# A change to a kernel

A Trainium2 kernel in Tile. Each change is traced through the code before it is run; then its result is given, and at the end why.

## The inputs

From the reference program:

~~~python
D_MODEL = 1024
BATCH = 1
SEQ = 2048
DEPTH = 1
GDN_HEADS = 8
GDN_HEAD_DIM = 128
GDN_WIDTH = GDN_HEADS * GDN_HEAD_DIM
GDN_CONV = 4
CHUNK = 64
CONV_WIDTH = 1024
SHORT_CONV = 3
MIX_WIDTH = GDN_WIDTH + CONV_WIDTH
EPS = 1e-6
PROJ_SPLITS = (
    3 * GDN_WIDTH,
    GDN_WIDTH,
    GDN_HEADS,
    GDN_HEADS,
    CONV_WIDTH,
    CONV_WIDTH,
    CONV_WIDTH,
    CONV_WIDTH,
)
PROJ_WIDTH = sum(PROJ_SPLITS)
kernel_name = "hybrid_gdn_shortconv_block"
_drawn_inputs = setup_inputs
def setup_inputs(seed: int = 0) -> dict:
    key = jax.random.key(seed)
    ks = jax.random.split(key, 12)
    f32 = jnp.float32
    x = jax.random.normal(ks[0], (BATCH, SEQ, D_MODEL), f32)
    norm_in_w = 1.0 + 0.02 * jax.random.normal(ks[1], (DEPTH, D_MODEL), f32)
    w_in = jax.random.normal(ks[2], (DEPTH, D_MODEL, PROJ_WIDTH), f32) * D_MODEL ** -0.5
    conv_qkv_w = jax.random.normal(ks[3], (DEPTH, GDN_CONV, 3 * GDN_WIDTH), f32) * GDN_CONV ** -0.5
    A_log = jnp.log(jax.random.uniform(ks[4], (DEPTH, GDN_HEADS), f32, minval=1.0, maxval=16.0))
    dt = jnp.exp(jax.random.uniform(ks[5], (DEPTH, GDN_HEADS), f32,
                                    minval=math.log(1e-3), maxval=math.log(1e-1)))
    dt_bias = dt + jnp.log(-jnp.expm1(-dt))
    gdn_norm_w = 1.0 + 0.02 * jax.random.normal(ks[6], (DEPTH, GDN_HEAD_DIM), f32)
    conv_w = jax.random.normal(ks[7], (DEPTH, SHORT_CONV, CONV_WIDTH), f32) * SHORT_CONV ** -0.5
    conv_b = 0.01 * jax.random.normal(ks[8], (DEPTH, CONV_WIDTH), f32)
    w_out = jax.random.normal(ks[9], (DEPTH, MIX_WIDTH, D_MODEL), f32) * MIX_WIDTH ** -0.5
    final_norm_w = 1.0 + 0.02 * jax.random.normal(ks[10], (D_MODEL,), f32)
    return {"x": x, "norm_in_w": norm_in_w, "w_in": w_in, "conv_qkv_w": conv_qkv_w,
            "A_log": A_log, "dt_bias": dt_bias, "gdn_norm_w": gdn_norm_w,
            "conv_w": conv_w, "conv_b": conv_b, "w_out": w_out,
            "final_norm_w": final_norm_w}
def setup_inputs(seed=0):
    import zlib
    import numpy as np
    out = dict(_drawn_inputs(seed))
    spreads = {}
    factors = {'norm_in_w': 2.811, 'gdn_norm_w': 7.763, 'conv_b': 8.0, 'final_norm_w': 2.923}
    for name, (base, spread) in spreads.items():
        noise = np.random.default_rng([zlib.crc32(name.encode()), seed]).standard_normal(out[name].shape)
        drawn = base * np.exp(spread * noise) if base else spread * noise
        out[name] = jnp.asarray(drawn.astype(out[name].dtype))
    for name, factor in factors.items():
        out[name] = (out[name] * factor).astype(out[name].dtype)
    return out
~~~

## The kernel

This version passes the check below. Parts that the changes do not touch are left out, as marked.

~~~python
import math
from contextlib import ExitStack
import concourse.bass as bass
import concourse.tile as tile
from concourse import mybir
from concourse.masks import make_identity
from concourse._compat import with_exitstack
F32 = mybir.dt.float32
F32R = mybir.dt.float32r
F16 = mybir.dt.float16
BF16 = mybir.dt.bfloat16
I32 = mybir.dt.int32
AF = mybir.ActivationFunctionType
ALU = mybir.AluOpType
AX = mybir.AxisListType
P = 128
EPS = 1e-6
NT4 = 6
PSUM = bass.MemoryType.PSUM
# ... lines 20 to 28 stand in the diff
def is_ap(x):
    return hasattr(x, "tensor") and hasattr(x, "ap")
class Clock:
    def __init__(self):
        self.t = dict.fromkeys(ORDER, 0.0)
        self.dma = {"SP": 0.0, "ACT": 0.0}
        self.wr, self.rd, self.last = {}, {}, {}
        self.func = None
        self.n = 0
        self.rows = {}
    def box(self, ap):
        ten = ap.tensor
        name = ten.name
        row = self.rows.get(name)
        if row is None:
            row = 0
            if ap.space != DRAM:
                row = 1
                for n in list(ten.shape)[1:]:
                    row *= n
            self.rows[name] = row
        pat = list(ap.ap)
        off = ap.offset
        if row:
            p0, f0 = divmod(off, row)
            p1 = p0 + pat[0][1]
            pat = pat[1:]
        else:
            p0, p1, f0 = 0, 1, off
        f1 = f0 + 1
        for step, n in pat:
            f1 += abs(step) * (n - 1)
        return name, p0, p1, f0, f1
    @staticmethod
    def run_of(ap):
        run, rest = 1, list(ap.ap)
        if ap.space != DRAM:
            rest = rest[1:]
        for step, n in reversed(rest):
            if step == run:
# ... lines 69 to 79 left out
    def parts(self, a, k):
# ... lines 81 to 86 left out
        for key, v in k.items():
            if key == "accum_out":
# ... lines 89 to 105 left out
    def cost(self, eng, op, outs, ins, a, k):
# ... lines 107 to 122 left out
        if eng == "ACT":
# ... lines 124 to 127 left out
            if "accum_out" in k:
# ... lines 129 to 150 left out
    def emit(self, eng, op, a, k):
# ... lines 152 to 156 left out
        if op == "dma_start":
# ... lines 158 to 164 left out
            self.dma[eng] = max(self.dma[eng], start + 1.5) + n * size / (RATE[eng] * run / (run + 700)) + 0.1
# ... lines 166 to 203 left out
def hybrid_layer_kernel(ctx, tc, x, norm_in_w, w_in, conv_qkv_w, A_log, dt_bias, gdn_norm_w,
# ... lines 205 to 207 left out
    PE, ACT, DVE, POOL, SP = (Engine(clk, r, k) for r, k in zip(
        (nc.tensor, nc.scalar, nc.vector, nc.gpsimd, nc.sync), ORDER))
    T, D = x.shape[-2], x.shape[-1]
    H = A_log.shape[-1]
    G = conv_b.shape[-1] // P
    KD = D // P
    KT = KD // 2
# ... lines 215 to 217 left out
    CB = BLK // P
    KM = H + G
# ... lines 220 to 222 left out
    assert BLK == 512 and KT == 4 and T == 2 * HALF
# ... lines 224 to 231 left out
    colc = colb + G * P
    colh = colc + G * P
    colzc = colh + G * P
# ... lines 235 to 244 left out
    dram = ctx.enter_context(tc.tile_pool(name="dram", bufs=1, space=DRAM))
# ... lines 246 to 256 left out
    def spawn(gen, prio=2):
        seq[0] += 1
        tasks.append([prio, seq[0], 0.0, gen])
        tasks.sort(key=lambda t: (t[0], t[1]))
    def mark(*key):
        done.add(key)
        marks[0] += 1
    def step(t):
        before = clk.n, marks[0]
# ... lines 266 to 280 left out
    def idle(until=None):
# ... lines 282 to 284 left out
        if not wakes:
            raise RuntimeError(f"nothing left to wait for at {now()}: "
# ... lines 287 to 293 left out
    def need(*keys):
        while not all(k in done for k in keys):
            yield None
    def wait_for(*keys):
        stall(lambda: all(k in done for k in keys))
    def do(fn, *a, back=BACK, lead=None, **k):
        e = fn.eng
        lead = LEAD[e] if lead is None else lead
        while True:
            t = clk.ready(e, a, k)
            cur, q = now(), clk.t[e]
            late = t > (cur if lead < 0 else max(cur, q)) + lead
            if not late and q <= cur + back:
                break
            yield max(t - max(lead, 0.0) if late else 0.0, q - back, cur + 0.1)
        fn(*a, **k)
# ... lines 310 to 331 left out
            where[tag] = clk.last.get(name, 0.0)
            slots[kind].append(tag)
        marks[0] += 1
    def t4(name):
        tag = earliest("t4")
        t_ = tp.tile([P, HALF + 3], F32, tag=tag, name=name)
        where[t_.tensor.name] = "t4", tag
        return t_
    def room(n=1):
        while len(slots["t4"]) < n:
            yield None
    free4 = rel
    def either(n=512):
        return POOL if max(now(), clk.t["POOL"]) + 0.2 + 0.0026 * n <= \
            max(now(), clk.t["DVE"]) + 1.0 + 0.001 * n else DVE
    mixd = dram.tile([T // P, P, KM, P], F32, name="mixd")
    zd = dram.tile([2 * H, P, HALF], F32, name="zd")
    NR = 4
    QW = BLK // NR
    x1d = dram.tile([7, P, KT, NR, 2, QW], F16, name="x1d")
    x0d = dram.tile([7, P, KT, NR, 2, QW], F16, name="x0d")
    wod = [dram.tile([P, 2, D], F16, name=f"wod{k}") for k in range(KM)]
    once = hd.tile([P, NC, P], F32, tag="vp", name="once")
    rows_a, rows_b, mid = once[:, 0, :], once[:, 1, :], once[:, 2, :]
    xt0 = []
    for n in range(2 * CB):
        x2 = hd.tile([P, NC * P], F32, tag=("kq", "NA")[n // CB] + str(n // 2 % 2), name="x2", bufs=2)
        xt0.append(x2[:, 0:D])
    nexpA = const([P, H], "nexpA")
    dtb = const([P, H], "dtb")
    n1, n2, n3 = 4 * 3 * H, 3 * G, G
    for i in range(CB):
        SP.dma_start(xt0[i], xf[i * P:(i + 1) * P, :])
        if i == 0:
            SP.dma_start(rows_b[0:KD, :], norm_in_w[0].rearrange("(t c) -> t c", c=P))
            SP.dma_start(rows_b[KD:KD + 1, :], gdn_norm_w)
    plan, pairs = [], []
    def pair(kind, half, i):
        c = {"kq": (colk, colq), "vz": (colv, colz), "ca": (colc, colh), "cb": (colb, colzc)}[kind]
# ... lines 371 to 380 stand in the diff
            order.append((half, h))
            pair("kq", half, h)
            if grp == 0 and i == 0:
                plan.append(("gates", half, 0, None))
            n, m = PLAN[qt][i]
            for c in convs[:n]:
                pair(*c)
            pair("vz", half, h)
            for c in convs[n:n + m]:
                pair(*c)
            convs = convs[n + m:]
        QOF += [qt] * (len(pairs) - n0)
        for p in range(n0, len(pairs)):
            if half == 0:
                WID.append(len(prep))
                prep.append(p)
            else:
                WID.append(WID[pairs.index((0,) + pairs[p][1:])])
    NP = len(prep)
    NA_ = QOF.count(0)
    last_of = [len(QOF) - 1 - QOF[::-1].index(qt) for qt in range(4)]
    raws, ops = {}, {}
    cred.update(raw=2, rawb=2, G1=1, G2=1, G3=1, G4=1, G7=1)
    wsc = const([P, NP, 5], "wsc")
    WG = 2 * KT * P
    wcd = [dram.tile([P, 7 * WG], F16, name=f"wc{n}") for n in range(NP)]
    junk_sq = const([P, D], "junk_sq", BF16)
    def rtag(w):
        return "rawb" if w < NA_ and w % 2 else "raw"
    def fetch_one(p, j):
        raw = wst.tile([P, KD, P], F32, tag=rtag(p), name="raw", bufs=2)
        col = pairs[prep[p]][3][j]
        raws[p, j] = raw
        return raw, w_in_v[:, :, col:col + P]
    cred["raw"] -= 2
    for j in (1, 0):
        SP.dma_start(*fetch_one(0, j))
    mark("raw", 0)
    def fetcher():
        for p in range(1, NP):
            for j in (1, 0):
                yield from hold(rtag(p))
                raw, src = fetch_one(p, j)
                yield from do(SP.dma_start, raw, src)
# ... lines 425 to 434 left out
    after = const([P, P], "after")
# ... lines 436 to 461 left out
        yield from do(DVE.tensor_scalar, o, r, gain, None, op0=ALU.mult)
# ... lines 463 to 475 left out
        yield from do(DVE.tensor_reduce, m1, m, axis=AX.X, op=ALU.max)
# ... lines 477 to 506 left out
        DVE.tensor_copy(fold[:, a * 32:(a + 1) * 32], fold[:, 0:32])
    S_all = const([P, H, P], "S_all")
    Wt = [const([P, NC, P], f"Wt{i}") for i in range(1)]
    for w in Wt:
        POOL.memset(w, 0.0)
    Vt = const([P, NC, 64], "Vt")
    POOL.memset(Vt, 0.0)
    halo = const([P, 3 * H, 3], "halo")
    halo_c = const([P, G, 2], "halo_c")
    X11, X21, XT2, X22, XT1, XT4, XT3 = range(7)
    xop = [hp.tile([P, KT, NR, 2, QW], F16, tag=f"X{o}", name="xop") for o in range(7)]
    def split16(dst, src):
        src = src.rearrange("p (r w) -> p r w", r=NR)
        yield from do(ACT.activation, dst[:, :, 0], src, AF.Copy)
        yield from do(either().tensor_tensor, dst[:, :, 1], src, dst[:, :, 0], op=ALU.subtract)
    def norm_tile(xx, junk):
        ss = sm.tile([P, 1], F32, tag="s2", name="s2", bufs=4)
        yield from do(ACT.activation, junk, xx, AF.Square, accum_out=ss)
        yield from do(DVE.tensor_scalar, ss, ss, 1.0 / D, EPS, op0=ALU.mult, op1=ALU.add)
        rs = sm.tile([P, 1], F32, tag="rs", name="rs", bufs=4)
        yield from do(POOL.tensor_tensor, rs, ss, nhalf_pow[:, 0:1], op=ALU.pow)
        yield from do(DVE.tensor_scalar, xx, xx, rs, None, op0=ALU.mult)
    def sx_of(kt):
        return cols_x[:, kt:kt + 1]
    def first_x():
        junk = hd.tile([P, 2, D], BF16, tag="nb", name="junk")
        for i in range(CB):
            now_all(norm_tile(xt0[i], junk[:, i % 2]))
        for i in range(CB, 2 * CB):
            SP.dma_start(xt0[i], xf[i * P:(i + 1) * P, :])
        load_rows()
        keep = [t4("xf") for _ in range(4)]
        kept = lambda k: keep[k // 2][:, (k % 2) * BLK:(k % 2 + 1) * BLK]
        def trans(pt, k, b):
            for i in range(CB):
                yield from do(PE.transpose, pt[:, i * P:(i + 1) * P],
                              xt0[b * CB + i][:, k * P:(k + 1) * P], ident)
        def block0():
            for k in range(KD):
                pt = yield from acq("t")
                yield from trans(pt, k, 0)
                o = xop[X11 if k < KT else X21]
                yield from do(ACT.activation, kept(k), pt, AF.Copy, scale=sx_of(k))
                rel(pt)
                yield from split16(o[:, k % KT], kept(k))
                mark("x", 0, X11 if k < KT else X21, k % KT)
        def block1():
            for i in range(CB, 2 * CB):
                yield from norm_tile(xt0[i], junk[:, i % 2])
            for kt in range(KT):
                a = hd.tile([P, 2, BLK], F32, tag="E", name="xa", bufs=2)
                c = [hd.tile([P, BLK], F32, tag="kst", name="xc", bufs=4) for _ in range(2)]
                f11, f21, f22, t1, t2, t3 = kept(kt), kept(kt + KT), a[:, 0], a[:, 1], c[0], c[1]
                pt = yield from acq("t")
                yield from trans(pt, kt + KT, 1)
                yield from do(ACT.activation, f22, pt, AF.Copy, scale=sx_of(kt + KT))
                rel(pt)
                pt = yield from acq("t")
                yield from trans(pt, kt, 1)
                yield from do(DVE.scalar_tensor_tensor, t1, pt, sx_of(kt), f11,
                              op0=ALU.mult, op1=ALU.subtract)
                yield from do(DVE.scalar_tensor_tensor, t3, pt, sx_of(kt), f22,
                              op0=ALU.mult, op1=ALU.subtract)
                rel(pt)
                yield from do(either().tensor_tensor, t2, f22, t1, op=ALU.subtract)
                for o, f in ((XT2, t2), (X22, f22), (XT1, t1)):
                    yield from split16(xop[o][:, kt], f)
                    mark("x", 0, o, kt)
                yield from do(either().tensor_tensor, f21, f21, t2, op=ALU.subtract)
                for o, f in ((XT4, f21), (XT3, t3)):
                    yield from split16(xop[o][:, kt], f)
                    mark("x", 0, o, kt)
            for x_ in keep:
                free4(x_)
            mark("x0")
        spawn(block0(), 0)
        spawn(block1(), 1)
    def later_x():
        yield from need(("x0",), ("rows",))
        xs = [hd.tile([P, NC * P], F32, tag="kq1", name="x2", bufs=2) for _ in range(2)]
        ovs = []
        for _ in range(2):
            o16 = hd.tile([P, NC * P], F32, tag="NA1", name="o16", bufs=2)
            ovs.append(o16.bitcast(F16)[:, 0:14 * QW].rearrange("p (o s w) -> p o s w", o=7, s=2))
        for r in range(NR):
            for j in range(2):
                t0 = HALF + j * BLK + r * QW
                yield from do(SP.dma_start, xs[j], xf[t0:t0 + P, :], lead=0.0)
            for j in range(2):
                yield from norm_tile(xs[j], junk_sq)
            for kt in range(KT):
                a = hd.tile([P, 4, QW], F32, tag="osq", name="xa")
                c = hd.tile([P, 3, QW], F32, tag="on", name="xc")
                ov = ovs[kt % 2]
                f11, f21, f22, t1, t2, t3, t4_ = [a[:, i] for i in range(4)] + [c[:, i] for i in range(3)]
                pt = yield from acq("t")
                for n, (kk, j) in enumerate(((kt, 0), (kt + KT, 0), (kt + KT, 1), (kt, 1))):
                    yield from do(PE.transpose, pt[:, n * P:(n + 1) * P], xs[j][:, kk * P:(kk + 1) * P], ident)
                yield from do(ACT.activation, f11, pt[:, 0:P], AF.Copy, scale=sx_of(kt))
                yield from do(ACT.activation, a[:, 1:3].rearrange("p a b -> p (a b)"), pt[:, P:3 * P],
                              AF.Copy, scale=sx_of(kt + KT))
                yield from do(DVE.scalar_tensor_tensor, t1, pt[:, 3 * P:], sx_of(kt), f11,
                              op0=ALU.mult, op1=ALU.subtract)
                yield from do(DVE.scalar_tensor_tensor, t3, pt[:, 3 * P:], sx_of(kt), f22,
                              op0=ALU.mult, op1=ALU.subtract)
                rel(pt)
                yield from do(ACT.activation, ov[:, 0:4, 0], a, AF.Copy)
                yield from do(either(QW).tensor_tensor, t2, f22, t1, op=ALU.subtract)
                yield from do(either().tensor_tensor, ov[:, 0:4, 1], a, ov[:, 0:4, 0], op=ALU.subtract)
                yield from do(either(QW).tensor_tensor, t4_, f21, t2, op=ALU.subtract)
                yield from do(ACT.activation, ov[:, 4:7, 0], c, AF.Copy)
                yield from do(either(3 * QW).tensor_tensor, ov[:, 4:7, 1], c, ov[:, 4:7, 0], op=ALU.subtract)
                yield from do(SP.dma_start, x1d[:, :, kt, r].rearrange("o p s w -> p o (s w)"),
                              ov.rearrange("p o s w -> p o (s w)"), lead=-1.0)
        mark("x1d")
    STORED = (X11, X21, X22, XT1, XT2, XT3, XT4)
    def store_x():
        for i, o in enumerate(PRODUCTS):
            yield from need(("x0",), (8 + i, 0))
            yield from do(ACT.dma_start, x0d[o].rearrange("p k r s w -> p (k r s w)"),
                          xop[o].rearrange("p k r s w -> p (k r s w)"))
        mark("x0d")
    def reload_x():
        yield from need(("x0d",))
        for qt in range(1, 4):
            for o in PRODUCTS:
                yield from need(("free", qt - 1, o))
# ... lines 634 to 640 stand in the diff
    def hold(kind):
        while cred[kind] == 0:
            yield None
        cred[kind] -= 1
    held = {}
    def scales():
        for p in range(NP):
            if p >= NA_:
                yield from need(("go", p))
            yield from need(("raw", p))
            s2, inv1, rho = (wsc[:, p, j:j + 1] for j in (1, 2, 4))
# ... lines 652 to 661 stand in the diff
            yield from do(DVE.tensor_scalar, rho, s2, inv1, None, op0=ALU.mult)
            yield from do(DVE.tensor_scalar, wsc[:, p, 2:4], wsc[:, p, 2:4], isx, None, op0=ALU.mult)
            mark("s", p)
    def parts_of(p):
        r1, r2 = raws[p, 0], raws[p, 1]
        return r1[:, 0:KT], r1[:, KT:KD], r2[:, 0:KT], r2[:, KT:KD]
    def gtag(w, tag):
        if w < NA_:
            return tag
        return {"G1": "G1", "G2": "G2", "G7": "G4", "G3": "G1", "G4": "G2"}[tag]
    def prepare_hi():
        for p in range(NP):
            yield from need(("s", p))
            s1, s2 = wsc[:, p, 0:1], wsc[:, p, 1:2]
            for tag, dep, nk in (("G1", "s", KD), ("G2", "st", KT), ("G7", "st", KT), ("G3", "st", KD), ("G4", "a12", KT)):
                yield from need((dep, p))
                yield from hold(gtag(p, tag))
                g = wst.tile([P, 2, nk, P], F16, tag=gtag(p, tag), name="g", bufs=1)
                src = {"G1": lambda: raws[p, 0], "G2": lambda: held[p][:, 0], "G7": lambda: held[p][:, 1],
                       "G3": lambda: raws[p, 1], "G4": lambda: parts_of(p)[1]}[tag]()
                yield from do(ACT.activation, g[:, 0], src, AF.Copy, scale=s2 if tag == "G3" else s1)
                held[p, tag] = g, src
                mark("h", p, tag)
    def prepare_lo():
        def keep(g, at, p, tag):
# ... lines 687 to 693 stand in the diff
        def low(p, tag, js, at):
            yield from need(("h", p, tag))
            g, src = held.pop((p, tag))
            s = wsc[:, p, 1:2] if tag == "G3" else wsc[:, p, 0:1]
            yield from do(DVE.scalar_tensor_tensor, g[:, 1], src, s, g[:, 0], op0=ALU.mult, op1=ALU.subtract)
            if p < NA_:
                for o, j in enumerate(js):
                    ops[p, j] = lambda k, s, o=o: g[:, s, o * KT + k, :]
                    mark("w", p, j)
            spawn(keep(g, at, p, tag), 2)
        for p in range(NP):
            yield from need(("s", p))
            rho = wsc[:, p, 4:5]
            A11, A12, A21, A22 = parts_of(p)
            st = wst.tile([P, 2, KT, P], F32, tag="st", name="st")
            held[p] = st
            yield from low(p, "G1", (0, 1), 0)
            yield from do(DVE.scalar_tensor_tensor, st[:, 1], A21, rho, A11, op0=ALU.mult, op1=ALU.subtract)
            yield from do(either().tensor_tensor, A21, A21, A22, op=ALU.add)
            yield from do(DVE.scalar_tensor_tensor, st[:, 0], A21, rho, A11, op0=ALU.mult, op1=ALU.subtract)
            mark("st", p)
            yield from do(either().tensor_tensor, A12, A12, st[:, 0], op=ALU.subtract)
            mark("a12", p)
            yield from low(p, "G2", (2,), 2)
            yield from low(p, "G7", (3,), 3)
            yield from low(p, "G3", (4, 5), 4)
            rel(rtag(p))
            yield from low(p, "G4", (6,), 6)
            rel(rtag(p))
            del raws[p, 0], raws[p, 1], held[p]
            if p == NA_ - 1:
                mark("first")
        mark("prepared")
    BIG = [("rawb", 2), ("rawb", 2), ("G3", 1)]
    SMALL = ["G7"]
    def reload_w():
        yield from need(("first",))
        nb = ns = 0
        for p in range(NA_, len(pairs)):
            src = wcd[WID[p]]
            for js, at, n in (((0, 1), 0, 2), ((2, 3), 2, 2), ((4, 5), 4, 2), ((6,), 6, 1)):
                for tag in {0: ("G1",), 2: ("G2", "G7"), 4: ("G3",), 6: ("G4",)}[at]:
# ... lines 736 to 743 left out
                g = wst.tile([P, n * WG], F16, tag=tag, name="gr", bufs=bufs)
                yield from do(SP.dma_start, g, src[:, at * WG:(at + n) * WG])
                if js == (2, 3):
                    v = g.rearrange("p (o s k c) -> p o s k c", o=2, s=2, k=KT)
                    for o, j in enumerate(js):
                        ops[p, j] = lambda k, s, v=v, o=o: v[:, o, s, k, :]
                else:
                    v = g.rearrange("p (s k c) -> p s k c", s=2, c=P)
                    for o, j in enumerate(js):
                        ops[p, j] = lambda k, s, v=v, o=o: v[:, s, o * KT + k, :]
# ... lines 754 to 767 left out
    def product(ps, p, half, j, start, stop=True):
# ... lines 769 to 772 left out
        for kt in range(KT):
            wait_for(("x", QOF[p], o, kt))
            for a, b in ((0, 0), (0, 1), (1, 0)):
                mm(psv, w(kt, a), xop[o][:, kt, :, b], start=start and kt == 0 and a + b == 0,
                   stop=stop and kt == KT - 1 and a == 1,
# ... lines 778 to 782 left out
    def quad(p, last_use):
        half = pairs[p][0]
# ... lines 785 to 811 left out
        spawn(chain(y, d), 0)
        spawn(sums(d), 0)
        for j in range(7):
# ... lines 815 to 830 left out
            else:
                for jj, g in ((1, "G1"), (2, "G2"), (3, "G7"), (5, "G3"), (6, "G4")):
                    if j == jj:
                        spawn(give(p, g), 0)
# ... lines 835 to 845 left out
    def gate_weights():
        raw = wst.tile([P, KD, 2 * H], F32, tag="wgr", name="wgr")
        yield from do(SP.dma_start, raw, w_in_v[:, :, colba:colba + 2 * H])
        ss = sm.tile([P, 2], F32, tag="wss", name="wss")
        pt = yield from acq("t")
        yield from do(ACT.activation, pt[:, 0:KD * 2 * H], raw.rearrange("p k c -> p (k c)"), AF.Square,
                      accum_out=ss[:, 0:1])
        yield from do(PE.matmul, pt[:, 0:1], ones, ss[:, 0:1], start=True, stop=True)
# ... lines 854 to 861 left out
    def gates(half):
# ... lines 863 to 865 left out
        for b in range(2):
            kind = "d"
            ps = take(kind)
            todo = [(X11, 0), (X21, KT)] if b == 0 else [(X11, 0), (XT1, 0), (X22, KT)]
            mms = [(o, k0, kt, s) for o, k0 in todo for kt in range(KT) for s in range(2)]
            for n, (o, k0, kt, s) in enumerate(mms):
                wait_for(("x", half, o, kt))
                mm(ps[0:4 * H, :].rearrange("p (r w) -> p r w", r=NR), wg[:, k0 + kt, :], xop[o][:, kt, :, s], start=n == 0, stop=n == len(mms) - 1)
            def evac(ps=ps, b=b):
# ... lines 875 to 877 left out
                if b:
                    spawn(gates_post(half, rows), 0)
            spawn(evac(), 0)
# ... lines 881 to 905 left out
        yield from do(ACT.activation, e, ab, AF.Exp, scale=-1.0)
        yield from do(DVE.tensor_scalar, ab, e, 2.0, None, op0=ALU.add)
        yield from do(DVE.reciprocal, ab, ab)
        s = small("s")
        yield from do(DVE.tensor_tensor, s, e, ab, op=ALU.mult)
        z = small("e")
        yield from do(DVE.tensor_tensor, z, s, s, op=ALU.mult)
# ... lines 913 to 917 left out
        yield from do(DVE.scalar_tensor_tensor, p, s, 2.0, p, op0=ALU.mult, op1=ALU.mult)
        yield from do(DVE.scalar_tensor_tensor, p, y, 0.0, p, op0=ALU.max, op1=ALU.add)
        g = small("s")
        yield from do(DVE.tensor_tensor, g, p, nexpA.unsqueeze(2).to_broadcast([P, H, NC]), op=ALU.mult)
        yield from do(DVE.tensor_scalar, beta, beta, 1.0, None, op0=ALU.add)
# ... lines 923 to 970 left out
    def conv_k(half, h, c1, c2, p, st):
        idx = order.index((half, h))
        st["kq"] = {}
        def make(b):
# ... lines 975 to 982 left out
            st["kq"][b] = hd.tile([P, CB, 2, P], F32, tag="kq" + side(idx), name="kq", bufs=2)
            mark("kqt", half, h, b)
            return st["kq"][b][:, :, 0, :], ("k", half, h, b)
        yield from taps(half, H + h, c1, [lambda: make(0), lambda: make(1)], p, 0, ("c1", p))
    def conv_q(half, h, c2, p, st):
        def make(b):
            yield from need(("kqt", half, h, b))
            return st["kq"][b][:, :, 1, :], ("q", half, h, b)
# ... lines 991 to 1001 left out
        yield from do(ACT.activation, z, z, AF.Silu, scale=sc_of(p, 3))
# ... lines 1003 to 1005 left out
    def sumsq(acc, src):
        yield from do(ACT.activation, junk_sq[:, 0:P], src, AF.Square, accum_out=acc)
    def gdn(half, h, st):
# ... lines 1009 to 1016 left out
        yield from do(SP.dma_start, E, gd[0, h:h + 1].to_broadcast([P, NC, P]), lead=0.0)
        yield from do(POOL.affine_select, out=E, in_=E, pattern=[[0, NC], [1, P]], compare_op=ALU.is_ge,
                      fill=-1e30, base=0, channel_multiplier=-1)
# ... lines 1020 to 1022 left out
        kqs = st["kq"]
# ... lines 1024 to 1028 left out
        ksts, NAs = {}, {}
        def kq(c):
            return kqs[c // CB][:, c % CB]
        def NA(c):
            return NAs[c // CB][:, c % CB]
        def decayed(c0, pq):
            for i in range(2):
                c = c0 + i
                yield from do(DVE.scalar_tensor_tensor, NA(c),
# ... lines 1038 to 1044 left out
        for b in range(2):
# ... lines 1046 to 1048 left out
            kst = ksts[b] = hd.tile([P, CB, P], F32, tag="kst", name="kst", bufs=4)
            sl = slice(b * CB, (b + 1) * CB)
            pk = yield from acq("t")
            for i in range(CB):
                yield from do(PE.transpose, pk[:, i * P:(i + 1) * P], kq(b * CB + i)[:, 0, :], ident)
# ... lines 1054 to 1064 left out
            NAs[b] = hd.tile([P, CB, 2, P], F32, tag="NA" + side(idx), name="NA", bufs=2)
            for c0 in range(b * CB, b * CB + CB, 2):
                pq = yield from acq("t")
                for i in range(2):
                    c = c0 + i
                    yield from do(PE.matmul, pq[:, i * 256:(i + 1) * 256], kq(c)[:, 0, :],
                                  kq(c).rearrange("p a i -> p (a i)"), start=True, stop=True)
                yield from decayed(c0, pq)
            for a in range(4):
                r0 = a * 32
                yield from do(SP.dma_start, nd[a, sl].rearrange("c r x -> r c x"),
                              NAs[b][r0:r0 + 32, :, 0, r0:r0 + 32], lead=0.0)
# ... lines 1077 to 1081 left out
        for a in range(4):
            yield from do(SP.dma_start, nb[a * npart:(a + 1) * npart].rearrange("p r x -> p (r x)"),
                          nd.rearrange("a c r x -> (a c) (r x)"), lead=0.0)
        mark("nbr", idx)
        W = Wt[0]
        spawn(invert(nb, W, idx), 1)
        sq = hd.tile([P, NC, P], F32, tag="E", name="sq", bufs=2)
        for b in range(2):
            sl = slice(b * CB, (b + 1) * CB)
            yield from do(DVE.transpose, sq[:, sl], kqs[b][:, :, 1, :])
            yield from do(ACT.activation, sq[:, sl], sq[:, sl], AF.Square)
# ... lines 1093 to 1095 left out
        yield from do(SP.dma_start, qe, gd[1, h:h + 1].to_broadcast([P, NC, P]), lead=0.0)
# ... lines 1097 to 1117 left out
        for a, q0 in ((0, 0), (2, 0), (1, 32)):
            r0 = a * 32
            yield from do(DVE.transpose, V[r0:r0 + 32, :, q0:q0 + 32], W[r0:r0 + 32, :, r0:r0 + 32])
        Q = hd.tile([P, NC, 64], F32, tag="Q", name="Q")
        N1 = NC * 32
        for a in (0, 2):
            p0, p1 = a * 32, a * 32 + 32
            pq = yield from acq("t")
            for c in range(NC):
                yield from do(PE.matmul, pq[p1:p1 + 32, c * 32:(c + 1) * 32], NA(c)[p0:p0 + 32, 0, p1:p1 + 32],
# ... lines 1128 to 1130 left out
            rel(pq)
        for a in (0, 2):
            p0, p1 = a * 32, a * 32 + 32
            pq = yield from acq("t")
            for c in range(NC):
                yield from do(PE.matmul, pq[p0:p0 + 32, c * 32:(c + 1) * 32], Q[p1:p1 + 32, c, 0:32],
                              W[p1:p1 + 32, c, p1:p1 + 32], start=True, stop=True)
                if a == 0:
                    yield from do(PE.matmul, pq[p1:p1 + 32, c * 32:(c + 1) * 32], W[p1:p1 + 32, c, p1:p1 + 32],
                                  Q[p1:p1 + 32, c, 0:32], start=True, stop=True)
            yield from do(ACT.activation, W[p0:p0 + 32, :, p1:p1 + 32],
                          pq[p0:p0 + 32, 0:N1].rearrange("p (c i) -> p c i", i=32), AF.Copy)
            if a == 0:
                yield from do(ACT.activation, V[p1:p1 + 32, :, 0:32],
                              pq[p1:p1 + 32, 0:N1].rearrange("p (c i) -> p c i", i=32), AF.Copy)
            rel(pq)
        pq = yield from acq("t")
        for c in range(NC):
            yield from do(PE.matmul, pq[64:128, c * 64:(c + 1) * 64], NA(c)[0:64, 0, 64:128], V[0:64, c, :],
                          start=True, stop=True)
        yield from do(ACT.activation, Q[64:128], pq[64:128, 0:NC * 64].rearrange("p (c i) -> p c i", i=64), AF.Copy)
        rel(pq)
        pq = yield from acq("t")
        for c in range(NC):
            yield from do(PE.matmul, pq[0:64, c * 64:(c + 1) * 64], Q[64:128, c, :], W[64:128, c, 64:128],
                          start=True, stop=True)
        yield from do(ACT.activation, W[0:64, :, 64:128], pq[0:64, 0:NC * 64].rearrange("p (c i) -> p c i", i=64),
                      AF.Copy)
        rel(pq)
        S = S_all[:, h, :]
        for b in range(2):
            po = yield from acq("o")
            po = po.rearrange("p (c i) -> p c i", i=P)
            for i in range(CB):
                c = b * CB + i
                first = half == 0 and c == 0
                pr = yield from acq("r")
                pa, pu, pe = pr[:, 0:P], pr[:, P:2 * P], pr[:, 2 * P:3 * P]
                r = sm.tile([P, P], F32, tag="r", name="r")
# ... lines 1170 to 1189 stand in the diff
    def gdn_post(half, h, b, po, qss):
        idx = order.index((half, h))
        nq = CB * 4
        sl = slice(b * nq, (b + 1) * nq)
        if idx or b:
            yield from need(("post", idx if b else idx - 1, 1 - b))
        pov = po.rearrange("p c i -> p (c i)")
        oc = hd.tile([P, BLK], F32, tag="oc", name="oc")
        yield from do(ACT.activation, oc, pov, AF.Copy, back=9.0)
        rel(po)
        if idx == 0:
            yield from need(("x1d",))
        ocv = oc.rearrange("p (a i) -> p a i", i=32)
        osq = hd.tile([P, nq, 32], F32, tag="osq", name="osq")
        on = hd.tile([P, nq, 32], F32, tag="on", name="on")
        yield from do(ACT.activation, osq, ocv, AF.Square)
        yield from do(DVE.transpose, on, osq)
        op = sm.tile([P, nq], F32, tag="op", name="op")
        yield from do(DVE.tensor_reduce, op, on, axis=AX.X, op=ALU.add)
        yield from do(DVE.scalar_tensor_tensor, op, qss[:, sl], EPS * P * P, op, op0=ALU.mult, op1=ALU.add)
        pt = yield from acq("t")
        yield from do(PE.matmul, pt[:, 0:nq], fold, op, start=True, stop=True)
        oss = sm.tile([P, nq], F32, tag="oss", name="oss")
        yield from do(DVE.tensor_scalar, oss, pt[:, 0:nq], 1.0 / P, EPS * EPS * P, op0=ALU.mult, op1=ALU.add)
        rel(pt)
        yield from do(POOL.tensor_tensor, oss, oss, nhalf_pow[:, 0:1].to_broadcast([P, nq]), op=ALU.pow)
        yield from need(("z", half, h))
        zb = hd.tile([P, BLK], F32, tag="on", name="zb")
        yield from do(SP.dma_start, zb, zd[idx][:, b * BLK:(b + 1) * BLK])
        yield from do(DVE.transpose, osq, oss.unsqueeze(2).to_broadcast([P, nq, 32]))
        yield from do(either().tensor_tensor, ocv, ocv, osq, op=ALU.mult)
        yield from do(DVE.scalar_tensor_tensor, zb, oc, gnw, zb, op0=ALU.mult, op1=ALU.mult)
        t0 = half * NC + b * CB
        yield from do(SP.dma_start, mixd[t0:t0 + CB, :, h, :].rearrange("t p i -> p t i"),
                      zb.rearrange("p (t i) -> p t i", i=P))
        mark("post", idx, b)
    def invert(nb, W, idx):
        npart = 4 * NC
        X = hd.tile([P, 8, 32], F32, tag="nbx", name="nbx")
# ... lines 1229 to 1240 left out
        for a in range(4):
            yield from do(SP.dma_start, wd.rearrange("a c (r g) x -> g (a c) r x", g=4)[a],
                          X[a * npart:(a + 1) * npart], lead=0.0)
        if idx:
            yield from need(("rec", idx - 1, 1))
        for a in range(4):
            r0 = a * 32
            yield from do(SP.dma_start, W[r0:r0 + 32, :, r0:r0 + 32], wd[a].rearrange("c r x -> r c x"), lead=0.0)
        mark("w", idx)
    cst = {}
    def conv_a(half, g, c1, c2, p):
        yield from need(("c1", p), ("c2", p), ("rows",))
        w = sm.tile([P, 4], F32, tag="wq", name="wc", bufs=6)
        yield from do(DVE.tensor_scalar, w[:, 0:3], cols_a[:, n1 + g:n1 + n2:G], sc_of(p, 2), sc_of(p, 3),
# ... lines 1255 to 1280 left out
        yield from do(ACT.activation, zc, zc, AF.Silu, scale=sc_of(p, 3))
        yield from do(either(HALF).tensor_tensor, y, y, zc, op=ALU.mult)
# ... lines 1283 to 1293 left out
    def prep_wo():
        yield from need(("prepared",))
        yield from hold("G1")
        ss = sm.tile([P, KM], F32, tag="wos", name="wos", bufs=1)
        for k in range(KM):
            r = wst.tile([P, D], F32, tag="raw", name="wor", bufs=2)
            yield from do(SP.dma_start, r, w_out_v[:, k, :])
            yield from do(ACT.activation, junk_sq, r, AF.Square, accum_out=ss[:, k:k + 1])
        s1 = sm.tile([P, 1], F32, tag="m1", name="wo1", bufs=1)
        yield from do(DVE.tensor_reduce, s1, ss, axis=AX.X, op=ALU.add)
# ... lines 1304 to 1332 left out
    def load_mix():
        yield from need(*[("mixc", 0, g) for g in range(G)],
                        *[("post", order.index((0, H - 1)), b) for b in range(2)])
        for t in range(NT):
            if t == NC:
                yield from need(*[("post", 2 * H - 1, b) for b in range(2)], *[("mixc", 1, g) for g in range(G)])
# ... lines 1339 to 1348 left out
    def split_mix():
        for t in range(NT):
            yield from need(("mr", t, 0))
            ss = sm.tile([P, 2], F32, tag="mss", name="mss")
            for h in range(2):
                yield from need(("mr", t, h))
                yield from do(ACT.activation, junk_sq, mraw[t, h], AF.Square, accum_out=ss[:, h:h + 1])
            pt = yield from acq("t")
            yield from do(PE.matmul, pt[:, 0:2], ones_b, ss.bitcast(BF16)[:, 1::2], start=True, stop=True)
# ... lines 1358 to 1367 left out
            for h in range(2):
                m = hd.tile([P, 2, KM // 2 * P], F16, tag=("kq", "NA")[t % 2] + "10"[t // 2 % 2], name="mm", bufs=2)
# ... lines 1370 to 1377 left out
    def load_res():
        yield from need(("quads",))
        for t in range(NT):
            yield from need(("mix", t % 2, 1))
            if t >= 4:
                yield from need(("outd", t - 4))
            res[t] = wst.tile([P, D], F32, tag=("raw", "rawb")[t % 2], name="res", bufs=2)
            yield from do(SP.dma_start, res[t], xf[t * P:(t + 1) * P, :])
            mark("res", t)
    def finish(t, n, ps):
        yield from need(("res", t))
        xx = res[t][:, n * NW:(n + 1) * NW]
        yield from do(DVE.scalar_tensor_tensor, xx, ps, msc[:, t, 1:2], xx, op0=ALU.mult, op1=ALU.add, back=9.0)
        rel(ps)
        yield from do(ACT.activation, junk_sq[:, 0:NW], xx, AF.Square, accum_out=stat[:, n, t:t + 1])
        if n < NN - 1:
            return
        ss = stat[:, 0, t:t + 1]
        for m in range(1, NN):
            yield from do(DVE.tensor_tensor, ss, ss, stat[:, m, t:t + 1], op=ALU.add)
        yield from do(DVE.tensor_scalar, ss, ss, 1.0 / D, EPS, op0=ALU.mult, op1=ALU.add)
        yield from do(POOL.tensor_tensor, ss, ss, nhalf_pow[:, 0:1], op=ALU.pow)
        yield from need(("fnw",))
        for m in range(NN):
            c = slice(m * NW, (m + 1) * NW)
            yield from do(DVE.scalar_tensor_tensor, res[t][:, c], res[t][:, c], ss, fnw[0][:, c],
                          op0=ALU.mult, op1=ALU.mult)
            yield from do(SP.dma_start, outf[t * P:(t + 1) * P, c], res[t][:, c])
        mark("outd", t)
    fnw = [None]
    def load_fnw():
        yield from need(("quads",))
        fnw[0] = wst.tile([P, D], F32, tag="G3", name="fnw", bufs=1)
        yield from do(SP.dma_start, fnw[0], final_norm_w.rearrange("(a d) -> a d", a=1).to_broadcast([P, D]))
        mark("fnw")
    spawn(fetcher(), 0)
    first_x()
    spawn(scales(), 0)
    spawn(prepare_hi(), 1)
# ... lines 1417 to 1423 stand in the diff
    spawn(prep_wo(), 2)
    spawn(load_wo(), 1)
    spawn(load_mix(), 1)
    spawn(split_mix(), 1)
    sts = {}
    for n, (kind, half, i, p) in enumerate(plan):
        if kind == "gates":
            gates(half)
            continue
        end = p == len(pairs) - 1
        last = p in last_of
        for w in range(NA_, NP):
            if p >= NA_ and w - NA_ <= 1 + PACE * (p - NA_):
                mark("go", w)
        stall(lambda: len(slots["t4"]) >= (3 if kind == "vz" else 2))
        acc = t4("vacc")[:, 0:HALF] if kind == "vz" else None
        if kind == "kq":
            st = sts[half, i] = {}
            spawn(gdn(half, i, st), 1)
        c1, c2 = quad(p, last)
        if kind == "kq":
            spawn(conv_k(half, i, c1, c2, p, st), 1)
            spawn(conv_q(half, i, c2, p, st), 1)
        elif kind == "vz":
            spawn(conv_v(half, i, c1, acc, p, sts[half, i]), 2)
            spawn(gate_z(half, i, c2, p), 2)
        elif kind == "ca":
            spawn(conv_a(half, i, c1, c2, p), 3)
        elif kind == "cb":
            spawn(conv_b_(half, i, c1, c2, p), 3)
    mark("quads")
    spawn(load_res(), 1)
    spawn(load_fnw(), 2)
    def mm_out(t, k, ps, ns):
        wait_for(("wo", k), ("mix", t, k // (KM // 2)))
        m = mixs[t, k // (KM // 2)]
        kk = k % (KM // 2)
        for a, b in ((0, 0), (0, 1), (1, 0)):
            for n in ns:
# ... lines 1463 to 1465 left out
    for ts in groups:
# ... lines 1467 to 1471 left out
        for n in range(NN):
            for t in ts:
# ... lines 1474 to 1476 left out
                spawn(finish(t, n, pss[t][n]), 0)
# ... lines 1478 to 1514 left out
~~~

## The check

Each version is built for the chip and then run in the instruction-level simulator with its race detector on. The run must end, and the outputs must be finite and agree with the reference within bounds. A version can fail by a data race, a semaphore race, a deadlock, NaN or inf, wrong values, a read of memory that it has not written, or a refusal by the build. The simulator fills memory that was never written with NaN and refuses most reads of bytes that still belong to an earlier tile. Tile gives a tile its slot at its first write; tiles of one tag take their slots in the order in which the code first writes them, while other ready work may be reordered; a deadlock over slots is found when the kernel is built.

## Change 1, to the kernel above

~~~diff
--- before.py
+++ after.py
@@ -20,9 +20,13 @@
 DRAM = bass.MemoryType.DRAM
 BACK = 1.2
 DRAIN, SEM = 0.2, 0.06
-SAFE = -4.0
-RATE = {"SP": 330e3, "ACT": 200e3}
-PLAN = (((4, 0), (2, 0), (1, 0), (1, 0)), ((2, 0),) * 4, ((2, 0),) * 4, ((1, 0), (1, 0), (1, 1), (0, 4)))
+SAFE = -6.0
+XL = -4.0
+RL = -0.4
+RATE = {"SP": 330e3, "ACT": 250e3}
+GA = 5
+PLAN = (((4, 0), (3, 0), (2, 0), (1, 0)), ((2, 0), (3, 0), (2, 0), (3, 0)),
+        ((1, 0), (2, 0), (1, 0), (2, 0)), ((0, 0), (1, 0), (1, 0), (0, 4)))
 PACE = 0.8
 LEAD = {"PE": -0.4, "ACT": 0.0, "DVE": 0.0, "POOL": 0.0, "SP": -2.0}
 ORDER = ("PE", "ACT", "DVE", "POOL", "SP")
@@ -371,10 +375,10 @@
         plan.append((kind, half, i, len(pairs)))
         pairs.append((half, kind, i, (c[0] + i * P, c[1] + i * P)))
     order, QOF, WID, prep = [], [], [], []
-    HH, GG = H // 2, G // 2
+    HH = H // 2
     for qt in range(4):
         grp, half = divmod(qt, 2)
-        convs = [(f, half, grp * GG + g) for g in range(GG) for f in ("ca", "cb")]
+        convs = [(f, half, g) for g in (range(GA, G) if grp else range(GA)) for f in ("ca", "cb")]
         n0 = len(pairs)
         for i in range(HH):
             h = grp * HH + i
@@ -634,7 +638,7 @@
                 src = x1d[STORED.index(o)] if qt % 2 else x0d[o]
                 xop[o] = hp.tile([P, KT, NR, 2, QW], F16, tag=f"X{o}", name="xop")
                 yield from do(ACT.dma_start, xop[o].rearrange("p k r s w -> p (k r s w)"),
-                              src.rearrange("p k r s w -> p (k r s w)"))
+                              src.rearrange("p k r s w -> p (k r s w)"), lead=XL)
                 for kt in range(KT):
                     mark("x", qt, o, kt)
     PRODUCTS = (X11, X21, XT2, XT3, XT1, XT4, X22)
@@ -652,10 +656,10 @@
             ss = sm.tile([P, 2], F32, tag="wss", name="wss")
             for j in range(2):
                 yield from do(ACT.activation, junk_sq, raws[p, j].rearrange("p k c -> p (k c)"),
-                              AF.Square, accum_out=ss[:, j:j + 1], lead=SAFE if p else None)
+                              AF.Square, accum_out=ss[:, j:j + 1], lead=SAFE if p > 1 else None)
             pt = yield from acq("t")
             yield from do(PE.matmul, pt[:, 0:2], ones_b, ss.bitcast(BF16)[:, 1::2], start=True, stop=True,
-                          lead=-3.0 if p else None)
+                          lead=-3.0 if p > 1 else None)
             yield from pow2_below(wsc[:, p, 0:2], pt[:, 0:2], 8192.0)
             rel(pt)
             yield from do(DVE.reciprocal, wsc[:, p, 2:4], wsc[:, p, 0:2])
@@ -687,7 +691,7 @@
             n = 1
             for d in g.shape[1:]:
                 n *= d
-            yield from do((ACT if p < NA_ else SP).dma_start, wcd[p][:, at * WG:at * WG + n], g.rearrange("p s k c -> p (s k c)"))
+            yield from do(SP.dma_start, wcd[p][:, at * WG:at * WG + n], g.rearrange("p s k c -> p (s k c)"))
             mark("kept", p, tag)
             if p >= NA_:
                 rel(gtag(p, tag))
@@ -1170,20 +1174,20 @@
                 if first:
                     yield from do(DVE.tensor_scalar, r, vp[:, c, :], -1.0, None, op0=ALU.mult, back=9.0)
                 else:
-                    yield from do(PE.matmul, pa, kq(c)[:, 0, :], S, start=True, stop=True)
+                    yield from do(PE.matmul, pa, kq(c)[:, 0, :], S, start=True, stop=True, lead=RL)
                     yield from do(DVE.scalar_tensor_tensor, r, pa, dec[:, 0, h, c:c + 1], vp[:, c, :],
                                   op0=ALU.mult, op1=ALU.subtract, back=9.0)
-                    yield from do(PE.matmul, po[:, i, :], S, kq(c)[:, 1, :], start=True, stop=False)
-                yield from do(PE.matmul, pu, W[:, c, :], r, start=True, stop=True)
+                    yield from do(PE.matmul, po[:, i, :], S, kq(c)[:, 1, :], start=True, stop=False, lead=RL)
+                yield from do(PE.matmul, pu, W[:, c, :], r, start=True, stop=True, lead=RL)
                 u = sm.tile([P, P], F32, tag="u", name="u")
                 yield from do(ACT.activation, u, pu, AF.Copy, back=9.0)
-                yield from do(PE.matmul, pe, ksts[b][:, i, :], u, start=True, stop=True)
+                yield from do(PE.matmul, pe, ksts[b][:, i, :], u, start=True, stop=True, lead=RL)
                 if first:
                     yield from do(DVE.tensor_copy, S, pe, back=9.0)
                 else:
                     yield from do(DVE.scalar_tensor_tensor, S, S, dec[:, 2, h, c:c + 1], pe,
                                   op0=ALU.mult, op1=ALU.add, back=9.0)
-                yield from do(PE.matmul, po[:, i, :], u, NA(c)[:, 1, :], start=first, stop=True)
+                yield from do(PE.matmul, po[:, i, :], u, NA(c)[:, 1, :], start=first, stop=True, lead=RL)
                 rel(pr)
             mark("rec", idx, b)
             spawn(gdn_post(half, h, b, po, qss), 1)
@@ -1417,7 +1421,7 @@
     spawn(prepare_lo(), 1)
     spawn(gate_weights(), 1)
     spawn(use_rows(), 1)
-    spawn(later_x(), 2)
+    spawn(later_x(), 1)
     spawn(reload_x(), 1)
     spawn(store_x(), 3)
     spawn(reload_w(), 1)
~~~

### Trace

1. The hunks, in order.
- Constants: `SAFE` goes from -4 to -6, `XL`, `RL` and `GA = 5` are new, `RATE["ACT"]` rises, and `PLAN` is rewritten.
- Plan building: `GG` is removed. Conv groups split 5/3 in place of 4/4. This touches `pairs`, `QOF`, `WID`, `prep`, `NA_`, `last_of` and `wcd`.
- `reload_x`: the ACT DMA into tag `X{o}` gets `lead=XL`.
- `scales`: the leads apply from `p > 1`. Tags are `wss`, `junk_sq` and PSUM kind "t".
- `keep`: the store of `g` to `wcd[p]` is always issued from SP.
- Recurrence: five matmuls into `pa`, `po`, `pu`, `pe` get `lead=RL`.
- `later_x` is spawned at priority 1, not 2. Tags include `kq1`, `NA1`, `osq`, `on`, PSUM kind "t" and DRAM `x1d`.

2. Does `PLAN` consume every conv pair? G = 1024/128 = 8, H = 8, HH = 4.
- grp 0 has g = 0..4, so 10 convs. grp 1 has g = 5..7, so 6.
- qt0: 4+3+2+1 = 10. qt1: 2+3+2+3 = 10. qt2: 1+2+1+2 = 6. qt3: 0+1+1+0+4 = 6.
- Each sum equals the length of `convs`. All `("mixc", half, g)` that `load_mix` needs can be produced.
- With odd counts a "ca" and its "cb" can be separated by "vz" and "kq". In qt0 at i=1 the list is ca2, cb2, ca3, and cb3 follows at i=2. The old plan had the same kind of split with `(1, 0)`, and "ca" still precedes "cb" because `convs` is sliced in order.

3. Do the indices hold? Each quarter has 8 head pairs plus its convs: 18, 18, 14, 14, total 64. The old split was 16 each, also 64.
- `NA_ = QOF.count(0)` = 18, was 16. `NP` = 18 + 14 = 32, unchanged, so `wsc` and the `wcd` list keep their sizes.
- `last_of` = [17, 35, 49, 63].
- `prep` = pairs 0..17, then 36..49. `WID` for p < 18 is p, which `prepare_lo` relies on in `ops[p, j]` under `if p < NA_`.
- For half 1, `pairs.index((0,) + pairs[p][1:])`: qt1 holds heads 0..3 and g 0..4, all present in qt0. qt3 holds heads 4..7 and g 5..7, all present in qt2. Every lookup succeeds.
- `GG` appears in no printed line after its removal. The left-out parts cannot be checked for it.

4. Does the "go" pacing supply qt2 in time? The rule is `w - NA_ <= 1 + PACE * (p - NA_)`.
- p=18: bound 1, so w = 18, 19 go. p=26: bound 7.4, w up to 25. p=33: bound 13, up to rounding, so w=31 goes at p=33 or 34.
- Pair 36 needs w=18 and pair 49 needs w=31. Both are released before p=36, with more room than before, since qt1 is longer.
- `rtag`: "rawb" for odd w < 18, so the last is w=17. `reload_w` reuses "rawb" only after `need(("first",))`, marked at `p == NA_ - 1` after both `rel(rtag(p))`. The handover follows `NA_`.

5. What does `lead` alter? In `do`, `lead` only decides when `fn(*a, **k)` is traced. Operands are untouched, and `lead` is a named parameter, so it does not reach the builder.
- `RL` = -0.4 equals `LEAD["PE"]`, so the recurrence hunk passes the default value.
- `XL` = -4 delays the reload until the model's ready time is 4 units past. It stays behind `need(("free", qt - 1, o))`, and `mark("x", ...)` stays after the DMA, so `product` reads the new `xop[o]` only once its write is traced.
- With `p > 1`, pair 1's Square and matmul are traced earlier, still behind `need(("raw", p))`.

6. Can a new interleaving break the groups in `po`? The Trainium skill, PSUM, states that a first matmul clears the written-bits of the whole bank, and that a later non-first matmul then overwrites.
- Per chunk: `po[:, i, :]` gets `start=True, stop=False`, then `pu` and `pe` start in `pr`, then `po[:, i, :]` gets `start=first`.
- `pr` comes from `acq("r")` and `po` from `acq("o")`, two live tiles and so two banks. The next start in `po` is at i+1, after chunk i closes in the same generator.
- Matmuls of other tasks go to tiles they acquired themselves. The sum survives any interleaving.

7. Is the moved `keep` store legal and ordered? `g` and `wcd[p]` are both F16, so there is no cast. The Trainium skill, DMA: Bandwidth & Descriptors, lists plain copies for SP or ACT.
- The same page warns that a shared queue does not order a read after a write. Store and reload of `wcd` now both issue from SP for w < 18.
- Tile adds the wait from the tile's access history, provided the store is traced first. `mark("kept", p, tag)` follows the store. The matching wait in `reload_w` would lie in lines 736 to 743, which are left out; only the loop over tags is printed.
- Queue blocking: the store waits on `low`'s DVE write, traced earlier. Among its SP neighbours are the `fetcher` loads, guarded by `hold(rtag(p))`. For p < NA_ the G slots are returned by `give`, whose body is left out. A later `g` of that tag waits in Tile for the store's read, which is an earlier traced instruction.

8. Does the higher priority of `later_x` change tag order? It begins after `need(("x0",), ("rows",))`.
- `x0` is marked after `block1`, so all readers of `xt0` are traced. `xt0` n=0..7 use kq0, kq0, kq1, kq1, NA0, NA0, NA1, NA1, two slots each. The two `xs` take both `kq1` slots and the two `ovs` both `NA1` slots after those readers.
- Competitors: `make` allocates `"kq" + side(idx)` and `gdn` allocates `"NA" + side(idx)`. The guards in lines 975 to 982 and 1046 to 1048 are left out. Running `later_x` earlier moves its last use further ahead of these heads.
- `osq` and `on`: `gdn_post` has `if idx == 0: yield from need(("x1d",))` before allocating them, and later posts chain through `need(("post", ...))`. That line closes the overlap.
- `x1d` is read at qt=1, after `("free", 0, o)`. No printed line waits on `("x1d",)` in `reload_x`, but it needs `x0d`, and `later_x` now runs sooner while qt0 has grown to 18 pairs. The margin widens.

9. Shared `junk_sq` and `wss`. `junk_sq` is write-only, all from ACT, and tracked by Tile. `gate_weights` also allocates tag "wss" from `sm`, and pair 1's `ss` now comes earlier. The `bufs` of `sm` is left out. Live at once are at most one `scales` tile and one gate tile. A slot cycle would need a single slot; pair 0, already traced without a lead, overlapped `gate_weights` in the same manner.

10. Slot pressure on `t4` (6 slots). The main loop has `stall(lambda: len(slots["t4"]) >= (3 if kind == "vz" else 2))`. A "ca" result held over "vz" takes slots, as at qt1 i=1 (ca1... ca2 held across vz1 and kq2). What `conv_a` keeps is left out. With one tile held, five can return, above the three required. No SBUF shape grows.

11. Weighing. The plan sums, indices and pacing are consistent, and no arithmetic changes. Correctness rests on `need`, `hold` and Tile's tracking, not on the modelled times. The riskiest new access is the earlier `later_x` writing `osq`, `on` and `kq1`, closed for the first two by `need(("x1d",))`. A slot deadlock through the left-out guards remains possible but is not shown by the printed lines. The forecast is a pass.

Verdict before the run: it passes the check (chance of passing: 82 in 100).

### Result

The version read memory that it had not written, or went out of bounds.

~~~text
RuntimeError: Attempt to read data for sbuf tensor xf_270 (id: 68) accessed memory that's uninitialized
~~~

## Trying a fix

The message reports a read of unwritten bytes in SBUF tensor `xf_270`; 270 and id 68 only identify it. `t4("xf")` makes the four `keep` tiles. Only `block0` first writes `kept(k)`, k = 0 to 7, yet `block1` reads `kept(kt)` and `kept(kt + KT)` behind no mark; already kt = 0 needs `block0`'s fifth write. `do` waits on modelled times, which do not wait for an untraced write. Pair 1's Square and matmul, freed by `p > 1` of their leads in the priority-0 `scales`, likely shift that race over ACT and kind "t". A repair must order `block0`'s write and `split16` read before `block1`'s use and in-place update; its existing marks do both. `reload_x` reads `x1d` with no wait for it in the print, and `finish` reads `stat` behind no mark, so both get a wait too.

~~~diff
--- before.py
+++ after.py
@@ -559,4 +559,5 @@
                 yield from norm_tile(xt0[i], junk[:, i % 2])
             for kt in range(KT):
+                yield from need(("x", 0, X11, kt), ("x", 0, X21, kt))
                 a = hd.tile([P, 2, BLK], F32, tag="E", name="xa", bufs=2)
                 c = [hd.tile([P, BLK], F32, tag="kst", name="xc", bufs=4) for _ in range(2)]
@@ -632,5 +633,5 @@
         mark("x0d")
     def reload_x():
-        yield from need(("x0d",))
+        yield from need(("x0d",), ("x1d",))
         for qt in range(1, 4):
             for o in PRODUCTS:
@@ -1395,6 +1396,8 @@
         rel(ps)
         yield from do(ACT.activation, junk_sq[:, 0:NW], xx, AF.Square, accum_out=stat[:, n, t:t + 1])
+        mark("stat", t, n)
         if n < NN - 1:
             return
+        yield from need(*[("stat", t, m) for m in range(NN)])
         ss = stat[:, 0, t:t + 1]
         for m in range(1, NN):
~~~

Both `xf` halves are now written and split before `block1` touches them. `block1` waits before taking its E and kst tiles or a PSUM tile, so `block0` can go on. The other waits are for marks from tasks that do not need the waiter. No tile or slot is added. A tag-order deadlock in the left-out guards, or a second unordered read that this one hid, remains the main risk. Chance of passing: 77 in 100.

The patched version passed the check.

The run confirms that the patched version passes; it was not run on a chip. The waits in `block1` cure the fault. They stand earlier than needed: the transposes into `f22` need neither mark, and `f11` needs the write but not its `split16`, so the waits also forbid some orders that would be correct. The whole change is kept. No run tested the `x1d` and `stat` hunks alone, so neither is proven necessary. No run isolated the part of the change that moved `block1` ahead of `block0`'s write either; that it was the `p > 1` leads is inferred.

## Why change 1 failed

The rule comes from the code: `do` traces an instruction when the modelled clock allows, and Tile orders a read only after writes already traced. In the passing kernel only priority (0 against 1) and modelled timing kept `block0` ahead of `block1`.

By the code a chip would be harmed too: stale SBUF bytes would enter the `xop` operands.

The trace in hindsight. Step 11 is false: "Correctness rests on `need`, `hold` and Tile's tracking, not on the modelled times." It was assumed, not tested for every pair of tasks. Step 5 noted that "pair 1's Square and matmul are traced earlier" and checked only their own inputs, not which tasks they displace on ACT and on "t".

No step visited the `keep` tiles in `first_x`, though the missing `need` stood in printed code. That left the read open to a retiming, even if the clock's exact order could not be run by hand.

Step 8 has the same gap: "`x0` is marked after `block1`, so all readers of `xt0` are traced." `block1` alone marks `x0`, and `block0` also reads `xt0`, with no printed join before the patched version, whose waits in `block1` cover every k of `block0`. Step 8 also found that `reload_x` reads `x1d` with no printed wait and answered with "The margin widens", an argument from timing that already contradicts step 11. Step 11's "riskiest new access" is the wrong one too: the read that failed stands in unchanged code. The slot deadlock that step 11 left open did not appear in the patched version. The counts in steps 2 to 4 hold.

To carry over. When a change alters the plan, the issuing engines, leads, rates or priorities in a kernel whose tasks are traced by a modelled clock, list each tile that one task writes and another reads, unchanged code included. Unless the reader is spawned after the write is traced, or is held back by a slot or credit that is given back only after it, check that a `need` in the reader matches, directly or through a chain of other tasks' waits and marks, a `mark` placed after the write and, where the reader also updates the tile in place, after the writer's own last read.
